# A change to a kernel

A Trainium2 kernel in raw Bass. Each change is traced through the code before it is run; then its result is given, and at the end why.

## The inputs

From the reference program:

~~~python
D_MODEL = 1024
BATCH = 1
SEQ = 256
DEPTH = 2
D_A = 512
CONV_WIDTH = 3
H_B = 4
DK_B = 128
DV_B = 128
D_BK = H_B * DK_B
D_BV = H_B * DV_B
HGRN_CHUNK = 16
G_C = 4
GC_CH = 128
D_C = G_C * GC_CH
SGU_CHUNK = 128
D_FF = 2816
N_EXPERTS = 8
TOP_K = 2
D_FF_EXPERT = 2816
N_DENSE = (DEPTH + 1) // 2
N_MOE = DEPTH // 2
N_IN = 3 * D_A + 2 * D_BK + 2 * D_BV + 2 * D_C + 3 * D_MODEL
EPS = 1e-6
LB_FLOOR = 1e-30
kernel_name = "hybrid_conv_hgrn2_gmlp_moe_adaln"
_drawn_inputs = setup_inputs
def setup_inputs(seed: int = 0) -> dict:
    key = jax.random.key(seed)
    ks = jax.random.split(key, 32)
    f32 = jnp.float32
    def nrm(k, shape, scale):
        return jax.random.normal(k, shape, f32) * scale
    return {
        "x": nrm(ks[0], (BATCH, SEQ, D_MODEL), 1.0),
        "c": nrm(ks[1], (BATCH, D_MODEL), 1.0),
        "ada_w": nrm(ks[2], (DEPTH, D_MODEL, 6 * D_MODEL), D_MODEL ** -0.5),
        "ada_b": nrm(ks[3], (DEPTH, 6 * D_MODEL), 0.02),
        "norm_mix_w": 1.0 + nrm(ks[4], (DEPTH, D_MODEL), 0.02),
        "norm_ffn_w": 1.0 + nrm(ks[5], (DEPTH, D_MODEL), 0.02),
        "w_in": nrm(ks[6], (DEPTH, D_MODEL, N_IN), D_MODEL ** -0.5),
        "conv_w": nrm(ks[7], (DEPTH, CONV_WIDTH, D_A), CONV_WIDTH ** -0.5),
        "hgrn_lb_logits": nrm(ks[8], (DEPTH, D_BK), 0.5),
        "hgrn_norm_w": 1.0 + nrm(ks[9], (DEPTH, D_BV), 0.02),
        "sgu_norm_w": 1.0 + nrm(ks[10], (DEPTH, D_C), 0.02),
        "sgu_w": nrm(ks[11], (DEPTH, G_C, SGU_CHUNK, SGU_CHUNK), SGU_CHUNK ** -0.5),
        "sgu_b": 1.0 + nrm(ks[12], (DEPTH, G_C, SGU_CHUNK), 0.1),
        "w_br_a": nrm(ks[13], (DEPTH, D_A, D_MODEL), D_A ** -0.5),
        "w_br_b": nrm(ks[14], (DEPTH, D_BV, D_MODEL), D_BV ** -0.5),
        "w_br_c": nrm(ks[15], (DEPTH, D_C, D_MODEL), D_C ** -0.5),
        "w_o": nrm(ks[16], (DEPTH, D_MODEL, D_MODEL), D_MODEL ** -0.5),
        "ffn_w1": nrm(ks[17], (N_DENSE, D_MODEL, D_FF), D_MODEL ** -0.5),
        "ffn_w3": nrm(ks[18], (N_DENSE, D_MODEL, D_FF), D_MODEL ** -0.5),
        "ffn_w2": nrm(ks[19], (N_DENSE, D_FF, D_MODEL), D_FF ** -0.5),
        "moe_router_w": nrm(ks[20], (N_MOE, D_MODEL, N_EXPERTS), D_MODEL ** -0.5),
        "moe_router_b": nrm(ks[21], (N_MOE, N_EXPERTS), 0.01),
        "moe_w1": nrm(ks[22], (N_MOE, N_EXPERTS, D_MODEL, D_FF_EXPERT), D_MODEL ** -0.5),
        "moe_w3": nrm(ks[23], (N_MOE, N_EXPERTS, D_MODEL, D_FF_EXPERT), D_MODEL ** -0.5),
        "moe_w2": nrm(ks[24], (N_MOE, N_EXPERTS, D_FF_EXPERT, D_MODEL), D_FF_EXPERT ** -0.5),
        "final_norm_w": 1.0 + nrm(ks[25], (D_MODEL,), 0.02),
    }
def setup_inputs(seed=0):
    import zlib
    import numpy as np
    out = dict(_drawn_inputs(seed))
    spreads = {}
    factors = {'hgrn_lb_logits': 3.821,
     'hgrn_norm_w': 14.009,
     'sgu_norm_w': 17.71,
     'moe_router_b': 33.455,
     'final_norm_w': 7.944,
     'norm_ffn_w': 3.29}
    for name, (base, spread) in spreads.items():
        noise = np.random.default_rng([zlib.crc32(name.encode()), seed]).standard_normal(out[name].shape)
        drawn = base * np.exp(spread * noise) if base else spread * noise
        out[name] = __import__('jax').numpy.asarray(drawn.astype(out[name].dtype))
    for name, factor in factors.items():
        out[name] = (out[name] * factor).astype(out[name].dtype)
    return out
~~~

## The kernel

This version passes the check below. Parts that the changes do not touch are left out, as marked.

~~~python
from contextlib import ExitStack
import concourse.bass as bass
from concourse import mybir
P = 128
F32 = mybir.dt.float32
F32R = mybir.dt.float32r
I32 = mybir.dt.int32
U32 = mybir.dt.uint32
U8 = mybir.dt.uint8
ALU = mybir.AluOpType
ACT = mybir.ActivationFunctionType
AX_X = mybir.AxisListType.X
T = 256
TT = T // P
D = 1024
KD = D // P
HB = 4
FF = 2816
NF = FF // P
NE = 8
DEPTH = 2
EPS = 1e-6
LB_FLOOR = 1e-30
NLEV = 9
CAP = 104
JEX = -(-T // CAP) - 1
REX = (2 * T) // (CAP + 1)
MAXI = NE + REX
XROWS = CAP + -(-MAXI * CAP // P) * P
YFIRST = (NE - 1) * CAP
YROWS = YFIRST + -(-((MAXI - NE + 1) * CAP + 1) // P) * P
ZERO_BLOCKS = [("x", r) for r in range(CAP, XROWS, P)] + [("y", r) for r in range(YFIRST, YROWS, P)]
COLS = {n: 512 * c for c, n in enumerate(["ab", "ac", "ah", "q", "f", "i", "g", "u", "v"])}
GATE0 = {"a": 4608, "b": 5632, "c": 6656}
NO_LEVEL = [("f", 0), ("f", 1), ("q", 0), ("q", 1), ("i", 1)]
HEAD_GROUPS = ["f", "q", "ab", "ac", "ah", "i", "v", "u", "g"]
BRANCHES = ["a", "c", "b"]
ADA_B, LB_ROW, NA_ROWS = 0, 96, 104
NMIX, NFFN, CONV, HNW, SNW, NB_ROWS = 0, 16, 32, 56, 64, 72
PIECE = 1024
GROUPS = [list(range(4 * g, min(4 * g + 4, NF))) for g in range(-(-NF // 4))]
HID_PIECES = [8 if len(g) == 4 else 4 for g in GROUPS]
HID = sum(HID_PIECES)
NPC = HID + NF
RAW = 11
SPL = 6
AHEAD = SPL - 1
assert NPC % RAW == 0 and NPC % SPL == 0 and NPC % 3 == 0
NADA = 6 * DEPTH
START = [(s, h, p) for h in range(2) for s in (1, 0) for p in range(4)]
DIRECT = [(1, 0, 2), (0, 0, 2)]
PRODUCTS = [piece for piece in START if piece not in DIRECT]
START_GROUPS = HEAD_GROUPS[:2]
START_UNITS = [(0, g, j) for g in START_GROUPS for j in range(2)]
ADA_ORDER = [0, 1, 2, 3, 4, 5, 6, 7, 11, 8, 9, 10]
FFN_ADA = [5, 6, 7]
DOWN_ADA = [11]
LAST_ROWS = 3
BANKWISE = NF - LAST_ROWS
DOWN_TAKE = [int(f % 2 == 0 and f < 2 * KD) for f in range(NF)]
assert sum(DOWN_TAKE) == KD * len(DOWN_ADA)
FFN_TAKE = [3, 3, 2] * 3 + [0, 0]
assert sum(FFN_TAKE) == KD * len(FFN_ADA)
FFN_SUMS = {next(p for p in range(NF // 2) if sum(FFN_TAKE[:p + 1]) >= KD * (n + 1)) + 1: s
            for n, s in enumerate(FFN_ADA)}
G_END = [sum(HID_PIECES[:g + 1]) for g in range(len(GROUPS))]
G_W1 = [G_END[g] - HID_PIECES[g] // 2 for g in range(len(GROUPS))]
GATHER_AT = HID + 8
FINAL = [[slice(0, D)], [slice(0, D // 2), slice(D // 2, D)]]
LAST_TURN = 2
FILL_NORM, FILL_LOGITS = 6, 2
FILL_X, FILL_SCALE, FILL_SUM, FILL_SHIFT, FILL_CHUNK = 6, 5, 4, 3, 6
def unit_plan():
    plan = [("c", "D")] + [(("x", j), "A") for j in range(4)] + [(("vec", 0), "A")]
    for l in range(DEPTH):
        for g in HEAD_GROUPS:
            plan += [((l, g, j), "A" if g in ("f", "ab", "ac", "i", "u") else "D") for j in range(2)]
            if l == 0 and g == "q":
                plan += [(("wt", 0), "D"), (("wt", 1), "D")]
        for b in BRANCHES:
            plan += [((l, "gate" + b, j), "A") for j in range(4)]
            plan += [((l, "y" + b, j), "D") for j in range(4)]
        plan += [((l, "wo", j), "D") for j in range(4)]
        if l == 0:
            plan += [(("ffn", j), "D") for j in range(NF)] + [(("mod", s), "D") for s in DOWN_ADA]
    plan += [(("xtok", j), "A") for j in range(3)] + [("logits", "D")]
    plan += [(("htok", j), "A") for j in range(4)] + [(("xtok", 3), "A"), ("rank", "D")]
    plan += [(("g2", j), "A") for j in range(2)]
    return plan
def event_plan():
    plan = []
    for l in range(DEPTH):
        if l == 0:
            plan += [((0, "norm1"), "A"), (("half", 0), "D"), (("half", 1), "D")]
        else:
            plan += [((1, "norm1"), "A")]
        plan += [((l, "lev", j), "D") for j in range(NLEV)]
        plan += [((l, "sgu"), "D"), ((l, "o"), "D"), ((l, "ostat"), "A")]
        plan += [(("ada", 6 * l + s), "D") for s in (2, 4)]
        plan += [((l, "norm2"), "A"), (("ada", 6 * l + 3), "D")]
        if l == 0:
            plan += [(("ada", s), "D") for s in FFN_ADA]
            plan += [("down0", "D"), ("down1", "D")]
    plan += [("gather0", "tokens")]
    return plan
UNITS = unit_plan()
EVENTS = event_plan()
UNIT_AT = {k: n for n, (k, _) in enumerate(UNITS)}
EVENT_AT = {k: n for n, (k, _) in enumerate(EVENTS)}
def unit_signals():
    used = direct = 0
    signal = {}
    for key, _ in UNITS:
        kind = key[1] if len(key) == 3 and isinstance(key, tuple) else key[0]
        if kind in START_GROUPS and key[0] == 0:
            used += 1
            signal[key] = ("used", used, used)
        elif kind in ("i", "v", "ffn"):
            used += 4 if key[-1] % 2 == 0 else 0
            signal[key] = ("used", used, used)
        elif kind in HEAD_GROUPS or kind in ("gatea", "gateb", "gatec", "wo", "ya", "yb", "yc"):
            used += 1 if kind[0] == "y" else 2
            signal[key] = ("used", used, used)
        else:
            direct += 1
            used += NF if kind == "mod" else 0
            signal[key] = ("direct", direct, used)
    return signal, used
SIGNAL, NSPLIT = unit_signals()
USED0 = NSPLIT
def dense_pieces():
    sections = iter(ADA_ORDER)
    out = []
    def section():
        s = next(sections)
        return [(("ada", k), "ada_w", s // 6, k * P, (s % 6) * D, PIECE) for k in range(KD)]
    section(), section()
    for h in range(2):
        for piece in START:
            s, half, p = piece
            if half == h:
                kind = ("mod", DIRECT.index(piece)) if piece in DIRECT else ("start", PRODUCTS.index(piece))
                out.append((kind, "ada_w", 0, 2 * p * P, s * D + 512 * h, 512))
        if h:
            out += [("split", "w_in", 0, h * 512, COLS[g] + 256 * j, 256) for g in START_GROUPS for j in range(2)]
    for l in range(DEPTH):
        for g in HEAD_GROUPS:
            if l == 0 and g in START_GROUPS:
                pass
            elif g in ("i", "v"):
                out += [("split", "w_in", l, q * 256, COLS[g], 512) for q in range(4)]
            else:
                out += [("split", "w_in", l, q * 512, COLS[g] + 256 * j, 256) for j in range(2) for q in range(2)]
            if g == "f":
                two = section()
            if g == "f" and l:
                out += two[:4]
            if g == "ab" and l == 0:
                out[-2:] = two[:2] + out[-2:] + two[2:4]
            if g == "u":
                out += two[4:]
        for b in BRANCHES:
            gates = [("split", "w_in", l, q * 512, GATE0[b] + 256 * j, 256) for j in range(4) for q in range(2)]
            ada = section() if b != BRANCHES[0] else []
            for q, gate in enumerate(gates):
                out += [gate] + ada[q:q + 1]
            out += [("split", "w_br_" + b, l, 0, 256 * j, 256) for j in range(4)]
        out += [("split", "w_o", l, q * 512, 256 * j, 256) for j in range(4) for q in range(2)]
        if l == 0:
            ada = sum((section() for _ in FFN_ADA), [])
            for pair in range(NF // 2):
                out += [("split", w, 0, q * 512, 256 * pair, 256) for w in ("ffn_w1", "ffn_w3") for q in range(2)]
                out += ada[:FFN_TAKE[pair]]
                ada = ada[FFN_TAKE[pair]:]
            assert not ada
            ada = sum((section() for _ in DOWN_ADA), [])
            for f in range(NF):
                out += [("split", "ffn_w2", 0, f * P, 0, PIECE)] + ada[:DOWN_TAKE[f]]
                ada = ada[DOWN_TAKE[f]:]
    assert next(sections, None) is None
    return out
PIECES = dense_pieces()
RAW0 = len(PIECES)
SPLIT_POS = [pos for pos, p in enumerate(PIECES) if p[0] == "split"]
ADA_POS = [pos for pos, p in enumerate(PIECES) if p[0][0] in ("ada", "start")]
MOD_POS = [pos for pos, p in enumerate(PIECES) if p[0][0] == "mod"]
START_ADA = len(PRODUCTS)
WHOLE_AT = {len(START) // 2 - 1 + (0, 2, 4, 6)[n]: [n] for n in range(4)}
WIDE = 64
MORE_AT = len(START) + 3
ADA_DONE = {s: START_ADA + KD * n for n, s in enumerate(s for s in ADA_ORDER if s != 1)}
ZERO_AT = {SPLIT_POS[NSPLIT - 4 * (3 * len(BRANCHES) + 2) + 8 + 2 * n]: b for n, b in enumerate(ZERO_BLOCKS)}
FFN_END = SIGNAL["ffn", NF - 1][2]
assert len(SPLIT_POS) == NSPLIT and len(ADA_POS) == NADA * KD - len(DIRECT)
def emptied(plan, upto, who):
    return sum(1 for _, w in plan[:upto + 1] if w == who)
def program(nc, x, c, ada_w, ada_b, norm_mix_w, norm_ffn_w, w_in, conv_w, lb_logits, hgrn_norm_w,
            sgu_norm_w, sgu_w, sgu_b, w_br_a, w_br_b, w_br_c, w_o, ffn_w1, ffn_w3, ffn_w2,
            router_w, router_b, moe_w1, moe_w3, moe_w2, final_norm_w, out):
    W_BR = {"a": w_br_a, "b": w_br_b, "c": w_br_c}
    with ExitStack() as ctx:
        def sb(name, shape, dt=F32):
            return ctx.enter_context(nc.sbuf_tensor(name, shape, dt))
        def sem(name):
            return ctx.enter_context(nc.semaphore(name))
        psU = [ctx.enter_context(nc.psum_tensor(f"psU{i}", [P, 512], F32)) for i in range(4)]
        psA = [ctx.enter_context(nc.psum_tensor(f"psA{i}", [P, 512], F32)) for i in range(4)]
        T_BANKS = [psA[2 * (EVENT_AT["gather0"] % 2) + j] for j in range(2)]
        Y_BANKS = [psA[2 * ((EVENT_AT["gather0"] + 1) % 2) + j] for j in range(2)]
        raw = sb("raw", [P, RAW, PIECE])
        split = sb("split", [P, SPL, 2, PIECE], F32R)
        yS = sb("yS", [P, 2, HB, T], F32R)
        with ExitStack() as dense:
            hS = dense.enter_context(nc.sbuf_tensor("hS", [P, 2, KD, T], F32R))
            merged = dense.enter_context(nc.sbuf_tensor("merged", [P, KD, T], F32))
        hidE = sb("hidE", [P, 2, NF, CAP], F32R)
        xE = sb("xE", [P, 2, KD, CAP], F32R)
        sb("spare", [P, max(3 * KD * T - 2 * (NF + KD) * CAP, 0) + 2])
        adacc = sb("adacc", [P, D])
        xT = sb("xT", [P, KD, T])
        sig = sb("sig", [P, 4, 512])
        with ExitStack() as ffn:
            hid_hi = ffn.enter_context(nc.sbuf_tensor("hid_hi", [P, NF + 2, T], F32R))
            hid_16 = ffn.enter_context(nc.sbuf_tensor("hid_16", [P, 16, T], F32R))
        work = sb("work", [P, 10, 1024])
        sc = sb("sc", [P, 3, HB, P])
        masks = sb("masks", [P, NLEV - 1, P], U8)
        wT = sb("wT", [P, DEPTH, HB, P])
        sgub = sb("sgub", [P, DEPTH, HB, P])
        vecs = sb("vecs", [P, NA_ROWS + NB_ROWS])
        mod = sb("mod", [P, DEPTH, 48])
        wm = sb("wm", [P, DEPTH, 2, KD])
        cact = sb("cact", [P, KD])
        lbs = sb("lbs", [P, DEPTH, 3, HB])
        ident = sb("ident", [P, P])
        ones = sb("ones", [P, P])
        tri = sb("tri", [P, P])
        rstd = sb("rstd", [P, T])
        vst = sb("vst", [P, 8])
        early = sb("early", [P, 4])
        eps = sb("eps", [P, 1])
        small = sb("small", [P, 16])
        iotas = sb("iotas", [P, 2, P], I32)
        rtw = sb("rtw", [P, KD, NE])
        rtb = sb("rtb", [P, NE])
        route = sb("route", [P, 12, 2 * NE])
        cur = sb("cur", [P, 8])
        slots = sb("slots", [P, CAP])
        items = sb("items", [P, MAXI + 1])
        itemi = sb("itemi", [P, MAXI + 1], I32)
        nitem = sb("nitem", [P, 1], I32)
        prob = sb("prob", [P, 4])
        rows = sb("rows", [P, 2, 4])
        rowi = sb("rowi", [P, 2, 4], U32)
        chunk = sb("chunk", [P, JEX + 1, NE])
        lastrow = sb("lastrow", [P, 2])
        stored = sb("stored", [P, 1])
        mx8 = sb("mx8", [P, 2, 8])
        ix8 = sb("ix8", [P, 2, 8], U32)
        ov = sb("ov", [P, 8, NE * JEX])
        total = sb("total", [P, 3, 2 * NE * JEX])
        picked = sb("picked", [P, REX, NE * JEX])
        FB, KB, QB, GB, QT, KT, ITOK, AB, AC, AH = (work[:, j, :] for j in range(10))
        VTOK, UB, GS, YB, OSQ, OSD = AB, AC, KB, FB, KT, QT
        hid_lo = [hid_16[:, f, :] for f in range(16)] \
            + [yS[:, f // HB, f % HB, :] for f in range(NF - 16)]
        xrow = sig[:, :, :].rearrange("p a b -> p (a b)").rearrange("p (t d) -> p t d", t=TT)
        stackA = merged[:, 0, 0:P]
        stackB = merged[:, 1, 0:P]
        stackC = merged[:, 2, 0:P]
        wrow = AC.rearrange("p (l g s) -> p l g s", l=DEPTH, g=HB)
        def whole(n):
            return work[:, (0, 1, 2, 6)[n], :]
        htok = work[:, 0:2, :]
        oacc = work[:, 4:6, :]
        ye = work[:, 6, :]
        scf = sc[:, :, :, :].rearrange("p a b c -> p (a b c)")
        gwT = scf[:, 0:T]
        sel = scf[:, 2 * T:2 * T + 4 * CAP].rearrange("p (a t s) -> p a t s", a=2, t=TT)
        ada1 = work[:, 9, :]
        scale_acc = work[:, 3, :]
        factor = work[:, 3, 0:T].rearrange("p (t m) -> p t m", t=TT)
        g2bc = work[:, 7, :]
        g2col = work[:, 8, :]
        fwbc = adacc[:, :]
        xrow1 = work[:, 9, :]
        yg = work[:, 0:4, :]
        xrows = nc.dram_tensor("token_rows", (XROWS, D), F32, kind="Internal").ap()
        yrows = nc.dram_tensor("expert_rows", (YROWS, D), F32, kind="Internal").ap()
        s_small = sem("small_loaded")
        s_x = sem("x_loaded")
        s_more = sem("later_small_loaded")
        s_fw = sem("finalw_loaded")
        s_out = sem("out_stored")
        s_fhi = sem("ffn_tile_high")
        s_flo = sem("ffn_tile_low")
        s_sqsum = sem("squares_summed")
        s_cleared = sem("level_operands_cleared")
        s_dn = sem("down_first_bank_of_pair_ready")
        s_dx = sem("down_first_bank_of_pair_added")
        s_afree = sem("ada_products")
        s_mpc = sem("mod_piece_used")
        s_whole = [sem(f"whole_piece_{n}_loaded") for n in range(4)]
        s_rows = sem("rows_free")
        s_half = sem("half_section_summed")
        s_hf = sem("first_chunks_ready")
        s_c = sem("condition_loaded")
        s_rms = sem("row_roots_ready")
        s_rdiag = sem("row_factors_ready")
        s_pool = sem("pool_step")
        s_const = sem("constants_ready")
        s_unit = sem("unit_ready")
        s_uA = sem("act_unit_emptied")
        s_uD = sem("dve_unit_emptied")
        s_ev = sem("event_ready")
        s_eA = sem("act_event_emptied")
        s_eD = sem("dve_event_emptied")
        s_cact = sem("cact_ready")
        s_lbsig = sem("lb_sigmoid_ready")
        s_mod = sem("modulation_ready")
        s_sq = sem("squares_ready")
        s_xr = sem("normed_chunk_ready")
        s_hh = sem("h_high_ready")
        s_h = sem("h_low_ready")
        s_a = sem("act_step")
        s_v = sem("dve_step")
        s_sig = sem("sigmoid_ready")
        s_qk = sem("level_operands_ready")
        s_sc = sem("scores_zeroed")
        s_vst = sem("v_stat_ready")
        s_osq = sem("o_squares_ready")
        s_y = sem("branch_input_ready")
        s_yh = sem("branch_input_high")
        s_yl = sem("branch_input_low")
        s_mh = sem("merged_high")
        s_ml = sem("merged_low")
        s_mg = sem("merged_ready")
        s_sel = sem("selection_ready")
        s_gw = sem("g2_columns_ready")
        s_fr = sem("final_reciprocal")
        s_items = sem("items_ready")
        s_prob = sem("top2_prob_ready")
        s_zero = sem("zero_rows_ready")
        s_fill = sem("dram_rows_zeroed")
        s_idx = sem("row_indices_ready")
        s_xst = sem("token_rows_scattered")
        s_xld = sem("expert_tokens_loaded")
        s_yst = sem("expert_rows_stored")
        s_allst = sem("other_items_rows_stored")
        s_ygl = sem("expert_rows_gathered")
        s_lastg = sem("last_gates_ready")
        s_rt = sem("routing_ready")
        s_fin = sem("final_rows_ready")
        s_raw = [sem(f"piece{i}_loaded") for i in range(RAW)]
        s_hi = sem("act_high_parts")
        s_lo = sem("dve_low_parts")
        s_used = sem("pieces_used")
        s_silu = sem("hidden_silu_rows")
        s_hrow = sem("hidden_rows_ready")
        s_turn = sem("hidden_rows_turned")
        s_hhi = sem("hidden_high_ready")
        s_hlo = sem("hidden_low_ready")
        s_gath = sem("next_tokens_turned")
        s_tok = sem("first_tokens_gathered")
        s_xhi = sem("tokens_high_ready")
        s_xlo = sem("tokens_low_ready")
        s_sct = sem("scatter_results")
        s_add = sem("scatter_added")
        s_gate = sem("last_gates_turned")
        s_ye = sem("expert_rows_ready")
        s_yfirst = sem("expert_first_half_ready")
        block = ctx.enter_context(nc.Block())
        stacks = [
            (stackA[ADA_B:ADA_B + 96, :], ada_b.rearrange("l (r p) -> (l r) p", p=P)),
            (stackA[LB_ROW:LB_ROW + 8, :], lb_logits.rearrange("l (r p) -> (l r) p", p=P)),
            (stackB[NMIX:NMIX + 16, :], norm_mix_w.rearrange("l (r p) -> (l r) p", p=P)),
            (stackB[NFFN:NFFN + 16, :], norm_ffn_w.rearrange("l (r p) -> (l r) p", p=P)),
            (stackB[CONV:CONV + 24, :], conv_w.rearrange("l w (r p) -> (l w r) p", p=P)),
            (stackB[HNW:HNW + 8, :], hgrn_norm_w.rearrange("l (r p) -> (l r) p", p=P)),
            (stackB[SNW:SNW + 8, :], sgu_norm_w.rearrange("l (r p) -> (l r) p", p=P)),
        ]
        more_small = [
            (wrow.rearrange("p l g s -> p (l g) s"), sgu_w.rearrange("l g t s -> t (l g) s")),
            (sgub[:, :, :, :].rearrange("p l g t -> p (l g t)"),
             sgu_b.rearrange("(a l) g t -> a (l g t)", a=1).to_broadcast([P, DEPTH * HB * P])),
            (rtw[:, :, :], router_w[0].rearrange("(k p) e -> p k e", p=P)),
            (rtb[:, :], router_b.to_broadcast([P, NE])),
        ]
        @block.sync
        def _(sp):
            xr = x[0].rearrange("(t p) d -> p t d", p=P)
            sp.dma_start(xrow, xr).then_inc(s_x, 16)
            tensors = {"ada_w": ada_w, "w_in": w_in, "w_o": w_o, "ffn_w1": ffn_w1, "ffn_w3": ffn_w3, "ffn_w2": ffn_w2,
                       "w_br_a": w_br_a, "w_br_b": w_br_b, "w_br_c": w_br_c}
            ordinal = {pos: n for n, pos in enumerate(SPLIT_POS)}
            ada_n = {pos: n for n, pos in enumerate(ADA_POS)}
            def released(pos):
                use = PIECES[pos][0]
                if use == "split":
                    sp.wait_ge(s_lo, ordinal[pos] + 1)
                elif use[0] in ("ada", "start"):
                    sp.wait_ge(s_afree, ada_n[pos] + 1)
                else:
                    sp.wait_ge(s_mpc, use[1] + 1)
            for pos, (_, name, l, row, col, cols) in enumerate(PIECES):
                if pos >= RAW:
                    released(pos - RAW)
                k = PIECE // cols
                src = tensors[name][l, row:row + k * P, col:col + cols].rearrange("(k p) n -> p k n", p=P)
                sp.dma_start(raw[:, pos % RAW, :].rearrange("p (k n) -> p k n", k=k), src) \
                    .then_inc(s_raw[pos % RAW], 16)
                if pos in WHOLE_AT:
                    for n in WHOLE_AT[pos]:
                        if n == 0:
                            sp.wait_ge(s_rows, 1)
                        src = w_in[0, 0:512, COLS[START_GROUPS[n // 2]] + 256 * (n % 2):COLS[START_GROUPS[n // 2]] + 256 * (n % 2 + 1)]
                        sp.dma_start(whole(n).rearrange("p (k n) -> p k n", k=4), src.rearrange("(k p) n -> p k n", p=P)) \
                            .then_inc(s_whole[n], 16)
# ... lines 419 to 425 left out
            def item_sources(e):
                w1, w3 = (w[0, bass.ds(e, 1)].rearrange("a d f -> (a d) f") for w in (moe_w1, moe_w3))
                w2 = moe_w2[0, bass.ds(e, 1)].rearrange("a f d -> (a f) d")
                src = []
                for g, tiles in enumerate(GROUPS):
                    k = PIECE // (P * len(tiles))
                    cols = slice(tiles[0] * P, (tiles[-1] + 1) * P)
                    src += [(k, w[q * k * P:(q + 1) * k * P, cols].rearrange("(k p) n -> p k n", p=P))
                            for w in (w1, w3) for q in range(KD // k)]
                return src + [(1, w2[f * P:(f + 1) * P, :].rearrange("(k p) n -> p k n", p=P)) for f in range(NF)]
            def load_piece(n, k, src):
                slot = (RAW0 + n) % RAW
                sp.dma_start(raw[:, slot, :].rearrange("p (k n) -> p k n", k=k), src).then_inc(s_raw[slot], 16)
            def first_pieces(i, e):
                for n, (k, src) in enumerate(item_sources(e)[:RAW]):
                    sp.lower_ap(src)
                    sp.wait_ge(s_lo, (i - 1) * NPC + (NSPLIT + NPC - RAW + n + 1))
                    load_piece(n, k, src)
            def other_pieces(i, e):
                for n, (k, src) in list(enumerate(item_sources(e)))[RAW:]:
                    sp.lower_ap(src)
                    sp.wait_ge(s_lo, i * NPC + (NSPLIT + n - RAW + 1))
                    load_piece(n, k, src)
# ... lines 449 to 472 left out
            def link(ins):
                nonlocal step
                step += 1
                ins.then_inc(s_pool, 1)
                pool.wait_ge(s_pool, step)
# ... lines 478 to 533 left out
        def _(pe):
            units, events, pieces = [0], [0], [0]
            def open_unit(key):
                n = units[0]
                assert UNITS[n][0] == key, (key, UNITS[n])
                if n >= 4:
                    who = UNITS[n - 4][1]
                    pe.wait_ge(s_uA if who == "A" else s_uD, emptied(UNITS, n - 4, who))
                units[0] += 1
                return psU[n % 4]
            def open_event(key):
                n = events[0]
                assert EVENTS[n][0] == key, (key, EVENTS[n])
                if n >= 2:
                    who = EVENTS[n - 2][1]
                    pe.wait_ge(s_eA if who == "A" else s_eD, emptied(EVENTS, n - 2, who))
                events[0] += 1
                return psA[2 * (n % 2)], psA[2 * (n % 2) + 1]
            def mm(o, a, b, start, stop):
                return pe.matmul(o, a, b, start=start, stop=stop, skip_group_check=True)
            def next_split():
                n = pieces[0]
                pieces[0] += 1
                pe.wait_ge(s_lo, n + 1)
                return split[:, n % SPL, 0, :], split[:, n % SPL, 1, :]
            PASSES = ((0, 0), (0, 1), (1, 0))
            def tile(o, w, k, cols, first, end, x=None):
                for wp, hp in PASSES:
                    last = mm(o, w[wp][:, cols:cols + P], (x or hS)[:, hp, k, :], first and (wp, hp) == PASSES[0],
                              end and (wp, hp) == PASSES[-1])
                return last
# ... lines 565 to 592 left out
            def stat_pair(bank, count, j):
                pe.wait_ge(s_sq, 4 * (count - 2) + j + 1)
                for k in range(2):
                    last = mm(bank[:, 0:T], ones[:, :], sig[:, j, k * T:(k + 1) * T], j == 0 and k == 0,
                              j == 3 and k == 1)
                if j == 3:
                    last.then_inc(s_ev, 1)
                return last
            def stat_sum(bank, l):
                pe.wait_ge(s_sqsum, l + 1)
                mm(bank[:, 0:T], ones[:, :], sig[:, 0, 0:T], True, False)
            def ada_sum(s, bank=None):
                pe.wait_ge(s_afree, ADA_DONE[s])
                if bank is None:
                    bank = open_unit(("mod", s)) if s in DOWN_ADA else open_event(("ada", s))[0]
                acc = scale_acc if s % 6 == 4 else adacc
                for k in range(KD):
                    last = mm(bank[:, k:k + 1], acc[:, k * P:(k + 1) * P], ones[:, 0:1], True, True)
                last.then_inc(s_unit if s in DOWN_ADA else s_ev, 1)
            def fill(bank, count):
                for _ in range(count):
                    mm(bank[:, 0:P], ident[:, :], ones[:, :], True, True)
            def direct_piece(n):
                s, h, p = DIRECT[n]
                pos = MOD_POS[n]
                bank = psA[2 * (EVENT_AT["half", h] % 2) + 1 - s]
                pe.wait_ge(s_uD, emptied(UNITS, UNIT_AT["c"], "D"))
                pe.wait_ge(s_raw[pos % RAW], 16 * (pos // RAW + 1))
                for kk in range(2):
                    for m in range(4):
                        last = mm(bank[:, m * WIDE:(m + 1) * WIDE], raw[:, pos % RAW, (4 * kk + m) * P:(4 * kk + m + 1) * P],
                                  cact[:, 2 * p + kk:2 * p + kk + 1].to_broadcast([P, WIDE]), kk == 0 and m == 0, False)
                last.then_inc(s_mpc, 1)
            def half_section(s, h):
                acc = ada1 if s else adacc
                bank = psA[2 * (EVENT_AT["half", h] % 2) + 1 - s]
                first = (s, h) not in [piece[:2] for piece in DIRECT]
                pe.wait_ge(s_afree, max(i for i, piece in enumerate(PRODUCTS) if piece[:2] == (s, h)) + 1)
                for m in range(4):
                    last = mm(bank[:, m * WIDE:(m + 1) * WIDE], acc[:, (4 * h + m) * P:(4 * h + m + 1) * P], ones[:, 0:WIDE],
                              first, m == 3)
                    first = False
                last.then_inc(s_half if s else s_ev, 1)
            def stream(bank, count):
                for _ in range(count):
                    mm(bank[:, 0:T], ones[:, :], sgub[:, 0, 0:2, :].rearrange("p g t -> p (g t)"), True, True)
            def row_factors(bank):
                pe.wait_ge(s_rdiag, 1)
                for tt in range(TT):
                    last = mm(bank[:, tt * P:(tt + 1) * P], factor[:, tt, :], ident[:, :], tt == 0, tt == TT - 1)
                last.then_inc(s_ev, 1)
# ... lines 644 to 682 left out
            def sgu_mix(l):
                pe.wait_ge(s_uD, emptied(UNITS, UNIT_AT[(l, "v", 1)], "D"))
                banks = open_event((l, "sgu"))
                for g in range(HB):
                    for tt in range(TT):
                        col = (g % 2) * T + tt * P
                        last = mm(banks[g // 2][:, col:col + P], VTOK[:, tt * 512 + g * P:tt * 512 + (g + 1) * P],
                                  wT[:, l, g, :], True, True)
                last.then_inc(s_ev, 1)
            def attend(l):
                pe.wait_ge(s_eD, emptied(EVENTS, EVENT_AT[(l, "lev", NLEV - 1)], "D"))
                pe.wait_ge(s_uA, emptied(UNITS, UNIT_AT[(l, "i", 1)], "A"))
                banks = open_event((l, "o"))
                for h in range(HB):
                    v0, v1 = (ITOK[:, tt * 512 + h * P:tt * 512 + (h + 1) * P] for tt in range(TT))
                    col = (h % 2) * T
                    o = banks[h // 2]
                    mm(o[:, col:col + P], v0, sc[:, 0, h, :], True, True)
                    mm(o[:, col + P:col + T], v0, sc[:, 2, h, :], True, False)
                    last = mm(o[:, col + P:col + T], v1, sc[:, 1, h, :], False, True)
                last.then_inc(s_ev, 1)
            def head_stat(l):
                pe.wait_ge(s_osq, l + 1)
                banks = open_event((l, "ostat"))
                for j in range(2):
                    last = mm(banks[j][:, :], ones[:, :], OSQ[:, j * 512:(j + 1) * 512], True, True)
                last.then_inc(s_ev, 1)
            def mixer(l):
# ... lines 711 to 723 left out
                def chunk(k):
                    if l and k == 0:
                        stream(psU[(units[0] - 1) % 4], FILL_NORM)
                    pe.wait_ge(s_h, 2 * KD * l + k + 1)
# ... lines 728 to 745 left out
                for n, b in enumerate(BRANCHES):
# ... lines 747 to 749 left out
                    for j in range(4):
# ... lines 751 to 754 left out
                        for m in range(2):
                            for k in range(4):
                                last = tile(bank[:, m * T:(m + 1) * T], w, k, k * 256 + m * P,
                                            m == 0 and k == 0, k == 3, yS)
                        last.then_inc(s_used, 1)
                    if n == 0:
                        ada_sum(6 * l + 2)
                def chunk_m(k):
                    if k % 2 == 0:
                        pe.wait_ge(s_ml, 4 * l + k // 2 + 1)
# ... lines 765 to 807 left out
                def down(f, w, ms):
                    for m in ms:
                        for wp, hp in PASSES:
                            last = mm(four[m // 2][:, (m % 2) * T:(m % 2 + 1) * T], w[wp][:, m * P:(m + 1) * P],
                                      hid_lo[f] if hp else hid_hi[:, f, :], f == 0 and m % 2 == 0 and (wp, hp) == (0, 0),
                                      f == NF - 1 and (wp, hp) == PASSES[-1])
                    return last
# ... lines 815 to 837 left out
            def turn_gating():
                pe.wait_ge(s_more, 16 * len(more_small))
                for l in range(DEPTH):
                    bank = open_unit(("wt", l))
                    for g in range(HB):
                        last = pe.transpose(bank[:, g * P:(g + 1) * P], wrow[:, l, g, :], ident[:, :])
                    last.then_inc(s_unit, 1)
# ... lines 845 to 865 left out
            def turn_rows(key, src, j):
                bank = open_unit((key, j))
                tt, half = j // 2, j % 2
                for m in range(4):
                    last = pe.transpose(bank[:, m * P:(m + 1) * P],
                                        src[:, 4 * half + m, tt * P:(tt + 1) * P], ident[:, :])
                last.then_inc(s_unit, 1)
# ... lines 873 to 900 left out
            def gather(banks):
                for m in range(KD):
                    for tt in range(TT):
                        last = mm(banks[m // 4][:, (m % 4) * CAP:(m % 4 + 1) * CAP], htok[:, tt, m * P:(m + 1) * P],
                                  sel[:, 0, tt, :], tt == 0, tt == 1)
                    if m % 4 == 3:
                        last.then_inc(s_tok, 1)
            def turn_tokens(banks):
                for m in range(KD):
                    last = pe.transpose(banks[m // 4][:, (m % 4) * CAP:(m % 4 + 1) * CAP],
                                        xrow1[0:CAP, m * P:(m + 1) * P], ident[0:CAP, 0:CAP])
                return last
            def turn_gates(bank):
                for tt in range(TT):
                    last = pe.transpose(bank[0:CAP, tt * P:(tt + 1) * P], sel[:, 1, tt, :], ident[:, :])
                return last
            def scatter(j):
                tt, half = j // 2, j % 2
                mm(psU[j][:, :], gwT[0:CAP, tt * P:(tt + 1) * P], ye[0:CAP, half * 512:(half + 1) * 512],
                   True, True).then_inc(s_sct, 1)
# ... lines 921 to 927 left out
            with pe.Fori(0, n_items) as i:
                def piece(n, stationary, outs):
                    pe.wait_ge(s_lo, i * NPC + (NSPLIT + n + 1))
                    for xs, ws in ((0, 0), (0, 1), (1, 0)):
                        for o, k, cols, first, end in outs:
                            last = mm(o, stationary(xs, k), split[:, (NSPLIT + n) % SPL, ws, cols],
                                      first and xs == 0 and ws == 0, end and xs == 1)
                    last.then_inc(s_used, 1)
                def turn(g):
                    pe.wait_ge(s_hrow, i * len(GROUPS) + (g + 1))
                    if g >= 2:
                        pe.wait_ge(s_hlo, i * len(GROUPS) + (g - 1))
                    for m in range(len(GROUPS[g])):
                        last = pe.transpose(T_BANKS[g % 2][:, m * CAP:(m + 1) * CAP],
                                            sig[0:CAP, 2 + g % 2, m * P:(m + 1) * P], ident[0:CAP, 0:CAP])
                    last.then_inc(s_turn, 1)
                n = 0
                for g, tiles in enumerate(GROUPS):
# ... lines 946 to 950 left out
                    for which in range(2):
                        o = psU[2 * (g % 2) + which][0:CAP, 0:width]
                        per = PIECE // width
                        for q in range(KD // per):
                            if (g, which) == (0, 0) and 2 * q == KD // per:
                                pe.wait_ge(s_xlo, i * 2 + 2)
                            piece(n, lambda xs, k: xE[:, xs, k, :],
                                  [(o, q * per + kk, slice(kk * width, (kk + 1) * width),
                                    q == 0 and kk == 0, q == KD // per - 1 and kk == per - 1) for kk in range(per)])
# ... lines 960 to 985 left out
        def _(act):
            step = [0]
            def link(ins):
                step[0] += 1
                ins.then_inc(s_a, 1)
                act.wait_ge(s_a, step[0])
            split_now = [0]
            def high_parts(upto):
                for n in range(split_now[0], min(upto, NSPLIT)):
                    pos = SPLIT_POS[n]
                    act.wait_ge(s_raw[pos % RAW], 16 * (pos // RAW + 1))
                    if n >= SPL:
                        act.wait_ge(s_used, n - SPL + 1)
                    copy(split[:, n % SPL, 0, :], raw[:, pos % RAW, :]).then_inc(s_hi, 1)
                split_now[0] = max(split_now[0], min(upto, NSPLIT))
            def unit(key):
                kind, count, used = SIGNAL[key]
                upto = used + (3 if key in START_UNITS else AHEAD)
                if "gate" in str(key):
                    upto = min(upto, SIGNAL[key[0], key[1], 3][2] + 4)
                elif key[0] == "ffn":
                    upto = used + 4
                if used:
                    high_parts(upto)
                act.wait_ge(s_used if kind == "used" else s_unit, count)
                return psU[UNIT_AT[key] % 4]
            def event(key):
                n = EVENT_AT[key]
                act.wait_ge(s_ev, n + 1)
                return psA[2 * (n % 2)], psA[2 * (n % 2) + 1]
            def copy(o, i):
                return act.activation(o, i, ACT.Copy)
# ... lines 1018 to 1031 left out
            def std(o, i, n):
                return act.activation(o, i, ACT.Sqrt, scale=1.0 / n, bias=eps[:, :])
# ... lines 1034 to 1076 left out
            def half(buf, j):
                return buf[:, j * 512:(j + 1) * 512]
            def mixer(l):
# ... lines 1080 to 1108 left out
                for n, b in enumerate(BRANCHES):
                    for j in range(4):
# ... lines 1111 to 1118 left out
                        if j == 0:
                            act.wait_ge(s_y, 3 * l + {"a": 1, "c": 2, "b": 3}[b])
                            src = {"a": AH, "c": UB, "b": YB}[b]
                            copy(yS[:, 0, :, :].rearrange("p a b -> p (a b)"), src).then_inc(s_yh, 1)
                high_parts(SIGNAL[l, "gateb", 3][2] + 4 + 4)
                for j in range(4):
# ... lines 1125 to 1129 left out
            def ffn_high(f):
                act.wait_ge(s_uD, emptied(UNITS, UNIT_AT[("ffn", f)], "D"))
                copy(hid_hi[:, f, :], sig[:, f % 4, T:2 * T]).then_inc(s_fhi, 1)
# ... lines 1133 to 1140 left out
            def item_high(i, n):
                pos = RAW0 + n
                act.wait_ge(s_raw[pos % RAW], i * (16 * NPC // RAW) + 16 * (pos // RAW + 1))
                act.wait_ge(s_used, i * NPC + (USED0 + n - SPL + 1))
                copy(split[:, (NSPLIT + n) % SPL, 0, :], raw[:, pos % RAW, :]).then_inc(s_hi, 1)
            def rows_out(key, dst, j):
                copy(dst[:, j // 2, (j % 2) * 512:(j % 2 + 1) * 512], unit((key, j))[:, :]).then_inc(s_uA, 1)
# ... lines 1148 to 1156 left out
            def tokens(bank, j):
                copy(xE[:, 0, 4 * j:4 * j + 4, :].rearrange("p a b -> p (a b)"), bank[:, 0:4 * CAP]).then_inc(s_xhi, 1)
            first_rows = psA[2 * (EVENT_AT["gather0"] % 2)], psA[2 * (EVENT_AT["gather0"] % 2) + 1]
            act.wait_ge(s_tok, 1)
# ... lines 1161 to 1165 left out
                def silu_rows(g):
                    width = len(GROUPS[g]) * P
                    act.wait_ge(s_used, i * NPC + (USED0 + G_W1[g]))
                    act.activation(sig[0:CAP, g % 2, 0:width], psU[2 * (g % 2)][0:CAP, 0:width],
                                   ACT.Silu).then_inc(s_silu, 1)
                def tiles_high(g):
                    tiles = GROUPS[g]
                    act.wait_ge(s_turn, i * len(GROUPS) + (g + 1))
                    copy(hidE[:, 0, tiles[0]:tiles[-1] + 1, :].rearrange("p a b -> p (a b)"),
                         T_BANKS[g % 2][:, 0:len(tiles) * CAP]).then_inc(s_hhi, 1)
# ... lines 1176 to 1206 left out
        def _(dve):
            step = [0]
            def link(ins):
                step[0] += 1
                ins.then_inc(s_v, 1)
            def settle():
                dve.wait_ge(s_v, step[0])
            split_now = [0]
            def low_parts(upto):
                for n in range(split_now[0], min(upto, NSPLIT)):
                    dve.wait_ge(s_hi, n + 1)
                    TTN(split[:, n % SPL, 1, :], raw[:, SPLIT_POS[n] % RAW, :],
                        split[:, n % SPL, 0, :].bitcast(F32), ALU.subtract).then_inc(s_lo, 1)
                split_now[0] = max(split_now[0], min(upto, NSPLIT))
            def unit(key):
                kind, count, used = SIGNAL[key]
                upto = used + (2 if key in START_UNITS else AHEAD - 1)
                if used:
                    low_parts(upto)
                dve.wait_ge(s_used if kind == "used" else s_unit, count)
                return psU[UNIT_AT[key] % 4]
            def lows_beside(key):
                low_parts(SIGNAL[key][2] + (2 if key in START_UNITS else AHEAD - 1))
            def unit_done(key):
                dve.wait_ge(s_uD, emptied(UNITS, UNIT_AT[key], "D"))
            def event(key):
                n = EVENT_AT[key]
                dve.wait_ge(s_ev, n + 1)
                return psA[2 * (n % 2)], psA[2 * (n % 2) + 1]
            TTN, TS, STT = dve.tensor_tensor, dve.tensor_scalar, dve.scalar_tensor_tensor
            BV = NA_ROWS
# ... lines 1238 to 1261 left out
            def lower_bounds():
                dve.wait_ge(s_cact, 2)
                dve.wait_ge(s_rows, 1)
                link(TS(lbs[:, 1, 0, :], lbs[:, 1, 0, :], 0.0, 1.0, ALU.max, ALU.min))
                settle()
                link(TS(lbs[:, 1, 1, :], lbs[:, 1, 0, :], -1.0, 1.0, ALU.mult, ALU.add))
                link(TS(lbs[:, 1, 2, :], lbs[:, 1, 0, :], LB_FLOOR, None, ALU.max))
                settle()
            def product(s, k):
# ... lines 1271 to 1299 left out
            def sum_squares(l):
                dve.wait_ge(s_sq, 8 * l + 2)
                link(TTN(sig[:, 0, :], sig[:, 0, :], sig[:, 1, :], ALU.add))
                dve.wait_ge(s_sq, 8 * l + 3)
                settle()
                link(TTN(sig[:, 0, :], sig[:, 0, :], sig[:, 2, :], ALU.add))
                settle()
                TTN(sig[:, 0, 0:T], sig[:, 0, 0:T], sig[:, 0, T:2 * T], ALU.add).then_inc(s_sqsum, 1)
# ... lines 1308 to 1355 left out
            def start_chunks(h, ks):
                dve.wait_ge(s_mod, h + 1)
                for k in ks:
                    STT(merged[:, k, :], xT[:, k, :], wm[:, 0, 0, k:k + 1], rstd[:, :], ALU.mult,
                        ALU.mult).then_inc(s_xr, 1)
# ... lines 1361 to 1391 left out
            def norm_low(l, second, k):
                dve.wait_ge(s_hh, KD * (2 * l + second) + k + 1)
                dve.wait_ge(s_xr, KD * (2 * l + second) + k + 1)
                sh = 24 * second + k
                STT(hS[:, 1, k, :], merged[:, k, :], mod[:, l, sh:sh + 1], hS[:, 0, k, :].bitcast(F32),
                    ALU.add, ALU.subtract).then_inc(s_h, 1)
            def half(buf, j):
                return buf[:, j * 512:(j + 1) * 512]
# ... lines 1400 to 1435 left out
            def gated(l, g, j, dst):
                bank = unit((l, g, j))
                dve.wait_ge(s_sig, SIG0[l] + {"q": 0, "g": 2}[g] + j + 1)
                TTN(half(dst, j), sig[:, j, :], bank[:, :], ALU.mult).then_inc(s_uD, 1)
            SIG0 = [0, 4 + NF]
            def turn_gating():
                for l in range(DEPTH):
                    bank = unit(("wt", l))
                    for g in range(HB):
                        ins = TTN(wT[:, l, g, :], bank[:, g * P:(g + 1) * P], tri[:, :], ALU.mult)
                    ins.then_inc(s_uD, 1)
            def mixer(l):
# ... lines 1448 to 1528 left out
                def ada_part(n, ks):
                    gates = SIGNAL[(l, "gate" + BRANCHES[n], 0)][2] - 2
                    for k in ks:
                        if n:
                            low_parts(gates + k + 1)
                        product(6 * l + 2 + n, k)
# ... lines 1535 to 1555 left out
                def branch_low(n):
                    dve.wait_ge(s_yh, 3 * l + n + 1)
                    src = {"a": AH, "c": UB, "b": YB}[BRANCHES[n]]
                    TTN(yS[:, 1, :, :].rearrange("p a b -> p (a b)"), src,
                        yS[:, 0, :, :].rearrange("p a b -> p (a b)").bitcast(F32), ALU.subtract).then_inc(s_yl, 1)
                def merged_low(j):
                    dve.wait_ge(s_mh, 4 * l + j + 1)
                    TTN(hS[:, 1, 2 * j:2 * j + 2, :], merged[:, 2 * j:2 * j + 2, :],
                        hS[:, 0, 2 * j:2 * j + 2, :].bitcast(F32), ALU.subtract).then_inc(s_ml, 1)
# ... lines 1565 to 1605 left out
            def ffn_low(f):
                dve.wait_ge(s_fhi, f + 1)
                TTN(hid_lo[f], sig[:, f % 4, T:2 * T], hid_hi[:, f, :].bitcast(F32), ALU.subtract).then_inc(s_flo, 1)
# ... lines 1609 to 1653 left out
            def item_low(i, n):
                dve.wait_ge(s_hi, i * NPC + (NSPLIT + n + 1))
                slot = (NSPLIT + n) % SPL
                TTN(split[:, slot, 1, :], raw[:, (RAW0 + n) % RAW, :], split[:, slot, 0, :].bitcast(F32),
                    ALU.subtract).then_inc(s_lo, 1)
# ... lines 1659 to 1665 left out
            def pair(row):
                return route[:, row, :].rearrange("p (t e) -> p t e", t=TT)
            SEL, LG, ONE, TWO, GATE, POS, IDX, TMP, CNT = 0, 1, 2, 3, 4, 5, 6, 7, 11
# ... lines 1669 to 1672 left out
            for tt in range(TT):
                link(dve.max(mx8[:, tt, :], route[:, LG, tt * NE:(tt + 1) * NE]))
            settle()
            TTN(cur[:, 0:2], mx8[:, :, 0], mx8[:, :, 1], ALU.subtract).then_inc(s_prob, 1)
# ... lines 1677 to 1700 left out
            NO = NE * JEX
# ... lines 1702 to 1762 left out
            def last_gates(tt):
                for k in range(2):
                    c = 2 * k + tt
                    link(TS(sel[:, 1, tt, :] if k == 0 else sel[:, 0, tt, :], slots[:, :], route[:, TMP, 4 + c:5 + c],
                            prob[:, c:c + 1], ALU.is_equal, ALU.mult))
                settle()
                TTN(sel[:, 1, tt, :], sel[:, 1, tt, :], sel[:, 0, tt, :], ALU.add).then_inc(s_lastg, 1)
            def tokens_low(bank, j):
                x_hi, x_lo = (xE[:, part, 4 * j:4 * j + 4, :].rearrange("p a b -> p (a b)") for part in range(2))
                TTN(x_lo, bank[:, 0:4 * CAP], x_hi.bitcast(F32), ALU.subtract).then_inc(s_xlo, 1)
            def expert_rows():
                for part in range(2):
                    o = slice(part * 512, (part + 1) * 512)
                    TTN(ye[0:CAP, o], Y_BANKS[part][0:CAP, :], g2bc[0:CAP, o],
                        ALU.mult).then_inc(s_ye if part else s_yfirst, 1)
# ... lines 1778 to 1784 left out
            def item(i, first):
                def hidden_rows(g):
                    width = len(GROUPS[g]) * P
                    three = psU[2 * (g % 2) + 1][0:CAP, 0:width]
                    dve.wait_ge(s_silu, i * len(GROUPS) + (g + 1))
                    s = sig[0:CAP, g % 2, 0:width]
                    dve.wait_ge(s_used, i * NPC + (USED0 + G_END[g]))
                    TTN(sig[0:CAP, 2 + g % 2, 0:width], s, three, ALU.mult).then_inc(s_hrow, 1)
                def tiles_low(g):
                    tiles = GROUPS[g]
                    dve.wait_ge(s_hhi, i * len(GROUPS) + (g + 1))
                    h_hi, h_lo = (hidE[:, part, tiles[0]:tiles[-1] + 1, :].rearrange("p a b -> p (a b)")
                                  for part in range(2))
                    TTN(h_lo, T_BANKS[g % 2][:, 0:len(tiles) * CAP], h_hi.bitcast(F32), ALU.subtract).then_inc(s_hlo, 1)
                LAST = len(GROUPS) - 1
# ... lines 1800 to 1847 left out
_INS = ["x", "c", "ada_w", "ada_b", "norm_mix_w", "norm_ffn_w", "w_in", "conv_w", "hgrn_lb_logits", "hgrn_norm_w",
        "sgu_norm_w", "sgu_w", "sgu_b", "w_br_a", "w_br_b", "w_br_c", "w_o", "ffn_w1", "ffn_w3", "ffn_w2",
        "moe_router_w", "moe_router_b", "moe_w1", "moe_w3", "moe_w2", "final_norm_w"]
def kernel(**inputs):
# ... lines 1852 to 1857 left out
    for name in _INS:
        a = _np.ascontiguousarray(inputs[name])
        arrays[f"in_{name}_dram"] = a
        args.append(nc.dram_tensor(f"in_{name}_dram", a.shape, _mybir.dt.from_np(a.dtype), kind="ExternalInput").ap())
    o = nc.dram_tensor("out_0_dram", (1, T, D), F32, kind="ExternalOutput").ap()
# ... lines 1863 to 1866 left out
~~~

## The check

Each version is built for the chip and then run in the instruction-level simulator with its race detector on. The run must end, and the outputs must be finite and agree with the reference within bounds. A version can fail by a data race, a semaphore race, a deadlock, NaN or inf, wrong values, a read of memory that it has not written, or a refusal by the build. The simulator fills memory that was never written with NaN and refuses most reads of bytes that still belong to an earlier tile. The race detector takes semaphore waits and drains, with what follows from them, as order. Queue order serves between TensorE's matmuls and transposes, except in the row-tile case below; on another engine it does not order a compute instruction's write after an earlier compute instruction's read, whatever the distance. It also counts as data races, when nothing orders them, two engines on one PSUM bank and 32-partition quadrant, reads included; two matmuls from different row tiles of one tiling mode into one bank and quadrant; and two Pool instructions in which different Q7 cores both read or both write the same 16 partitions, the cores being counted from each operand's start partition. A wait on an engine's compute instruction covers its earlier compute instructions. Most reads of SBUF or PSUM bytes last written under another tensor's name are refused, padding included.

## Change 1, to the kernel above

~~~diff
--- before.py
+++ after.py
@@ -22,7 +22,7 @@
 EPS = 1e-6
 LB_FLOOR = 1e-30
 NLEV = 9
-CAP = 104
+CAP = 128
 JEX = -(-T // CAP) - 1
 REX = (2 * T) // (CAP + 1)
 MAXI = NE + REX
@@ -214,8 +214,8 @@
             hS = dense.enter_context(nc.sbuf_tensor("hS", [P, 2, KD, T], F32R))
             merged = dense.enter_context(nc.sbuf_tensor("merged", [P, KD, T], F32))
         hidE = sb("hidE", [P, 2, NF, CAP], F32R)
-        xE = sb("xE", [P, 2, KD, CAP], F32R)
-        sb("spare", [P, max(3 * KD * T - 2 * (NF + KD) * CAP, 0) + 2])
+        sb("spare", [P, 3 * KD * T - 2 * NF * CAP])
+        xE = yS[:, :, :, :].rearrange("p a b t -> p a (b t)").rearrange("p a (k s) -> p a k s", k=KD)
         adacc = sb("adacc", [P, D])
         xT = sb("xT", [P, KD, T])
         sig = sb("sig", [P, 4, 512])
~~~

### Trace

1. The hunks.
   - Hunk 1 sets `CAP` from 104 to 128. It reshapes `hidE`, `slots`, `sel`, `gwT` use, `items`, `ov`, `total`, `picked`, `chunk`, both DRAM row tensors, `ZERO_BLOCKS`, and the column strides in `T_BANKS` and the token banks.
   - Hunk 2 drops the tensor `xE`, makes `spare` 3·KD·T − 2·NF·CAP floats, and makes `xE` a view of `yS`.

2. Derived counts. `JEX` = 2 − 1 = 1 (was 2), `REX` = 512 // 129 = 3 (was 4), `MAXI` = 11 (was 12). An expert holds at most 256 tokens, which is two chunks of 128, so one extra chunk per expert suffices. An extra chunk needs 129 of the 512 assignments, so at most three exist.

3. DRAM rows. `XROWS` = 128 + 1408 = 1536. Items 0 to 10 end at row 1408, and a prefetch of an item 11 would end at 1536, still inside. `YFIRST` = 896, and `YROWS` = 896 + ceil(513/128)·128 = 1536, which keeps one row past 1408. `ZERO_BLOCKS` is 11 x blocks from 128 to 1408 and 5 y blocks from 896 to 1408, all ending by 1536. That gives 16 blocks (was 15).

4. Does `ZERO_AT` still index properly? Its index is NSPLIT − 44 + 8 + 2n. With n = 15 that is NSPLIT − 6, a valid split piece of layer 1's `w_o`. The keys stay distinct. The zero source and the `s_fill` waits are in left-out lines, so this step cannot go further.

5. SBUF layout. `hS` is 4096 floats and `merged` 2048, together 6144. `hidE` is 2·22·128 = 5632 and `spare` 512, again 6144. So `adacc` starts exactly past the dense pair and cannot alias it. Formerly the region was 4576 + 1664 + 2 = 6242 floats. `slots` grows by 24 floats while `ov`, `total`, `picked` and `items` shrink. The total falls, so space is no issue.

6. The `xE` view. `yS` is [P, 2, 4, 256]: 1024 floats per part. Splitting (b t) into k = 8 gives s = 128 = `CAP`. `xE[:, 0, 4 * j:4 * j + 4, :]` is 512 contiguous floats, and the dtype stays F32R as the matmuls need. Every read of `xE` is of bytes that `tokens` and `tokens_low` write under `yS`'s own name.

7. Does a user of `yS` remain live when `tokens` writes it? Layer 0's `hid_lo[16..21]` is read by `down`, and layer 1's `copy(yS[:, 0...` rewrites it later in an unchanged protocol. The last dense readers are PE's `tile(..., yS)` in branch b of layer 1. ACT waits `act.wait_ge(s_tok, 1)`, signalled by PE's `gather` after them in its queue, and a wait on PE covers its earlier instructions. DVE's `branch_low` also reads `yS[:, 0]`; its `s_yl` gates the branch matmuls in the dense protocol, so it precedes too. `tokens_low` reads ACT's high half, and its `yS[:, 1]` readers were the same PE matmuls. The order holds given the usual `s_xhi` wait, whose call site is left out.

8. Does larger `hidE` hit something live? It now spans all of `hS` and `merged[:, 0:6]`. Old `xE` covered floats 4576 to 6240, written at the first tokens, so `merged` was already dead earlier than `hidE`'s first write. That write follows `s_turn`, which follows whole matmul groups of item 0. `hS` readers are dense-phase work, before the routing that `s_tok` depends on. Closed by `act.wait_ge(s_turn, i * len(GROUPS) + (g + 1))`.

9. PSUM. `bank[:, 0:4 * CAP]` is 512 fp32, exactly 2 KiB; the Trainium skill's PSUM page allows one bank per matmul output. `T_BANKS[g % 2][:, m * CAP:(m + 1) * CAP]` ends at 512 for m = 3. In `gather`, each m's `start` clears the bank's bits, yet the previous m has finished both `tt` passes, so nothing open is lost. Expert outputs `[0:CAP, ...]` take 128 partitions in the same four quadrants as 104 did.

10. Scratch. `sel` is `scf[512:1024]` of 1536 floats, clear of `gwT` at 0 to 256. `ident[0:CAP, 0:CAP]` is the whole identity. The writer of `slots` is left out. `xrow1[0:CAP]` uses all 128 partitions.

11. Routing with `JEX` = 1. `NO = NE * JEX` = 8, `total` is 16 wide and `picked` [P, 3, 8]. The sizes derive from the constants. The prefix loops and `row_numbers` are left out; no printed line fixes 16.

12. Semaphores. Item counts use `NPC`, `len(GROUPS)` and 2 per item, none depending on `CAP`, so the waits keep their values.

13. Weighing. No printed line fails. The riskiest new access is ACT's first write into `yS` as `xE`, closed by the `s_tok` wait behind PE's last branch matmuls. Hidden routing lines and the zero source leave some doubt. The forecast is a pass.

Verdict before the run: it passes the check (chance of passing: 82 in 100).

### Result

The version passed the check. It also gave the right result on a Trainium2 chip.

## Why change 1 passed

A near version was refused by the build:

~~~text
AssertionError: ran out of SBUF while allocating tensor rstd (dt.float32[128, 256]); need 1024B, have 0B (base=229344, top=229344)
  line 1863, in kernel: program(nc, *args, o)
  line 238, in program: rstd = sb("rstd", [P, T])
  line 203, in sb: return ctx.enter_context(nc.sbuf_tensor(name, shape, dt))
~~~

From that version to this one:

~~~diff
--- before.py
+++ after.py
@@ -215,6 +215,6 @@
             merged = dense.enter_context(nc.sbuf_tensor("merged", [P, KD, T], F32))
         hidE = sb("hidE", [P, 2, NF, CAP], F32R)
-        xE = sb("xE", [P, 2, KD, CAP], F32R)
-        sb("spare", [P, max(3 * KD * T - 2 * (NF + KD) * CAP, 0) + 2])
+        sb("spare", [P, 3 * KD * T - 2 * NF * CAP])
+        xE = yS[:, :, :, :].rearrange("p a b t -> p a (b t)").rearrange("p a (k s) -> p a k s", k=KD)
         adacc = sb("adacc", [P, D])
         xT = sb("xT", [P, KD, T])
~~~

The tightest place is SBUF space. With `CAP` at 128, `hidE` takes 2·22·128 = 5632 floats per partition. A separate `xE` would add 2·8·128 = 2048, and the old `spare` 2, so 7682 in all. The near version had exactly that, and its message reports 0 bytes left where `rstd` needs 1024. `spare` could not absorb the growth, because its `max(...)` was already at 0.

The line `xE = yS[:, :, :, :].rearrange(...)` removes those 2048 floats. `spare` then fills `hidE` out to 6144 floats, the size of `hS` plus `merged`, so `adacc` still starts past the dense pair. The region is 1538 floats, or 6152 bytes, smaller than in the near version. From the reported base, `rstd` then starts near 223192, and it and the tensors after it need about 4692 bytes before any padding, below the top of 229344.

The alias is sound because each part of `yS` holds 1024 floats, equal to 8·128, in the same dtype. ACT's `act.wait_ge(s_tok, 1)` follows PE's `gather`, which PE issues after the last branch matmuls that read `yS`. DVE's `branch_low` read is ordered through `s_yl` by the usual protocol; that wait's line is left out. The fit of the space rests on code and message.

The trace in hindsight. The forecast was right. Steps 5, 6 and 7 decided it: the region falls from 6242 to 6144 floats, the view has the exact shape, and the old readers of `yS` come before `s_tok`. Step 5 closed the space by comparison with the passing version, which is sound; the near version's refusal shows how little room there was. Step 7 relied on left-out lines for the `s_yl` and `s_xhi` waits. Steps 4, 10 and 11 left open the zero blocks' source and `s_fill` waits, the writer of `slots`, and the routing with `JEX` at 1; the passing run and the correct chip result settle these for the tested input. An item count reaching all three extra chunks is not shown to have run.

To carry over. When a capacity constant grows and a buffer is turned into a view of an older one, add up the freed region and the new tensors in bytes. Then name the last reader of the older buffer on each engine, and the wait that puts it before the first new write.
